# A change to a kernel

A Trainium2 kernel in raw Bass. Each change is traced through the code before it is run; then its result is given, and at the end why.

## The inputs

From the reference program:

~~~python
D_MODEL = 1024
BATCH = 1
SEQ = 128
DEPTH = 2
DEC_BATCH = 1
DEC_SEQ = 512
PAST_LEN = 128
GRID_W = 64
N_MIXERS = 2
N_DA = (DEPTH + 1) // 2
N_ML = DEPTH // 2
DA_HEADS = 8
DA_DK = 64
DA_DV = 2 * DA_DK
DA_QK = DA_HEADS * 2 * DA_DK
DA_V = DA_HEADS * DA_DV
ML_HEADS = 4
ML_DK = D_MODEL // 2 // ML_HEADS
ML_DV = D_MODEL // ML_HEADS
ML_QK = ML_HEADS * ML_DK
ML_V = ML_HEADS * ML_DV
ML_GATES = 2 * 2 * ML_HEADS
ML_IN = 2 * ML_QK + 2 * ML_V + ML_GATES
ML_CHUNK = 64
CONV_W = 3
D_FF = 2816
Q_BLOCK = 128
ROPE_THETA = 10000.0
ALPHA = (2 * DEPTH) ** 0.25
BETA = (8 * DEPTH) ** -0.25
EPS = 1e-5
kernel_name = 'hybrid_diffattn_mlstm_dit_step'
~~~

The reference program's inputs, by name, type and shape:

~~~text
x_prompt: float32 [1, 128, 1024]
x_sample: float32 [1, 512, 1024]
c: float32 [1, 1024]
cache_k: float32 [1, 1, 128, 8, 2, 64]
cache_v: float32 [1, 1, 128, 8, 128]
state_C: float32 [1, 1, 2, 4, 128, 256]
state_n: float32 [1, 1, 2, 4, 128]
state_m: float32 [1, 1, 2, 4]
c_ctx: float32 [1024]
ada_w: float32 [2, 1024, 6144]
ada_b: float32 [2, 6144]
ln_g: float32 [2, 2, 1024]
ln_b: float32 [2, 2, 1024]
da_w_qkv: float32 [1, 1024, 3072]
da_lam: float32 [1, 4, 64]
da_subln: float32 [1, 128]
da_w_o: float32 [1, 1024, 1024]
ml_w_in: float32 [1, 1024, 3088]
ml_conv_w: float32 [1, 3, 1024]
ml_conv_b: float32 [1, 1024]
ml_b_gate: float32 [1, 16]
ml_norm_w: float32 [1, 4, 256]
ml_w_out: float32 [1, 1024, 1024]
ffn_w_up: float32 [2, 1024, 5632]
ffn_conv_w: float32 [2, 3, 5632]
ffn_conv_b: float32 [2, 5632]
ffn_w_down: float32 [2, 2816, 1024]
~~~

## The kernel

This version passes the check below. Parts that the changes do not touch are left out, as marked.

~~~python
import math
from contextlib import ExitStack
import numpy as np
import concourse.bass as bass
from concourse import mybir
F32 = mybir.dt.float32
F32R = mybir.dt.float32r
ALU = mybir.AluOpType
ACT = mybir.ActivationFunctionType
AX = mybir.AxisListType
P = 128
D = 1024
KT = D // P
CTX, LAT = 128, 512
PAST = 128
C0, L0 = 0, CTX
TP = CTX + LAT
HALF = TP // 2
DFF = 2816
GH = DFF // P // 2
WMAX = GH * P
DA_HEADS, DK = 8, 64
ML_HEADS, MDK, MDV = 4, 128, 256
# ... lines 24 to 27 left out
LAM_INIT = 0.8 - 0.6 * math.exp(-0.3 * 0)
QSCALE = DK ** -0.5
# ... lines 30 to 35 stand in the diff
RUN = 7
PAD = 30
# ... lines 38 to 52 left out
U_QKV = 0
U_WO = U_QKV + 3 * DA_HEADS
# ... lines 55 to 69 left out
PART = {1: ((HALF, TP, 1),), 0: ((C0, L0, 0), (L0, HALF, 1))}
PIECES = ((0, 0, L0, 0, 0), (0, L0, HALF, L0, 1), (1, 0, HALF, HALF, 1))
SPANS = ((C0, C0 + CTX, 0), (L0, L0 + LAT, 1))
def _turn_uses():
    order = []
# ... lines 75 to 87 stand in the diff
def _ml_uses():
    order = [("a", 0), ("a", 1), ("g", 0)]
    for h in range(ML_HEADS):
        if h:
            order += [("a", 2 * h + 1), ("t", 5 * h - 1)]
        order += [("k", h), ("t", 5 * h)]
# ... lines 94 to 105 left out
    if what in "qk":
# ... lines 107 to 112 left out
def hybrid_step(nc, a, o):
    ctx = ExitStack()
    with ctx:
        def sb(name, shape, dt=F32, scope=ctx):
            return scope.enter_context(nc.sbuf_tensor(name, shape, dt))
        def ps(name, shape, scope=ctx):
            return scope.enter_context(nc.psum_tensor(name, shape, F32))
        def sem(name):
            return ctx.enter_context(nc.semaphore(name))
# ... lines 122 to 137 left out
        nst = sb("nst", [P, 2, ML_HEADS])
        mst = sb("mst", [P, 1])
# ... lines 140 to 148 stand in the diff
            fus = [sb(f"fus{k}", [P, TP], F32, s) for k in range(2)]
            fcv = [sb(f"fcv{k}", [P, TP], F32, s) for k in range(2)]
# ... lines 151 to 153 left out
            with ExitStack() as g:
                wnh = [sb(f"wnh{k}", [P, D], F32R, g) for k in range(2)]
# ... lines 156 to 176 stand in the diff
            Ah = sb("Ah", [P, 5, LAT], F32R, s)
            Al = sb("Al", [P, 5, LAT], F32R, s)
# ... lines 179 to 184 stand in the diff
            lamp = sb("lamp", [P, 2, DK], F32, s)
        with ExitStack() as s:
# ... lines 187 to 215 left out
            with ExitStack() as g:
# ... lines 217 to 219 left out
            hO = sb("hO", [P, 2, TP], F32, s)
            sig = sb("sig", [P, 2, TP], F32, s)
# ... lines 222 to 227 stand in the diff
            st_va = ps("st_va", [P, 2, 512], s)
        with ExitStack() as s:
            pspare = ps("pspare", [P, 2, 512], s)
            pmod = [ps(f"pmod{k}", [P, 4, 2 * RUN], s) for k in range(2)][::-1]
            prow = [ps(f"prow{k}", [P, 512], s) for k in range(2)]
        with ExitStack() as s:
            pspare2 = ps("pspare2", [P, 2, 512], s)
            pfrow = ps("pfrow", [P, 512], s)
# ... lines 236 to 244 left out
        vec_in, const_in, rope_in, ckv_in, swapped = (
            sem(n) for n in ("vec_in", "const_in", "rope_in", "ckv_in", "swapped"))
        w_landed = [sem(f"w_landed{k}") for k in range(2)]
        w_hi, w_lo = sem("w_hi"), sem("w_lo")
        mlast_done = sem("mlast_done")
        part_used, part_hi, part_lo = sem("part_used"), sem("part_hi"), sem("part_lo")
        tile_done = sem("tile_done")
        pj_copied = sem("pj_copied")
        pj_added = sem("pj_added")
        aw_landed = [sem(f"aw_landed{k}") for k in range(AS)]
        xin = [sem(f"xin{j}") for j in range(KT)]
# ... lines 256 to 261 stand in the diff
        row_copied, row_turned = sem("row_copied"), sem("row_turned")
        cond_ready, cond_padded, ones_ready = sem("cond_ready"), sem("cond_padded"), sem("ones_ready")
        h32_ready, h_hi, h_ready = sem("h32_ready"), sem("h_hi"), sem("h_ready")
        o_ready, x_ready = sem("o_ready"), sem("x_ready")
        mu_done, musq_ready, sq_ready, ss_ready, va_done, var_ready, rstd_ready, rstd_psum, xn_ready = (
            sem(n) for n in ("mu_done", "musq_ready", "sq_ready", "ss_ready", "va_done", "var_ready", "rstd_ready",
                             "rstd_psum", "xn_ready"))
        half_done, half_added, sx_half, ss_half, hh_hi, hh_lo = (
            sem(n) for n in ("half_done", "half_added", "sx_half", "ss_half", "hh_hi", "hh_lo"))
        conv_ready, silu_ready, prod_ready, g_hi, g_ready = (
            sem(n) for n in ("conv_ready", "silu_ready", "prod_ready", "g_hi", "g_ready"))
        out_done, y_ready = sem("out_done"), sem("y_ready")
        lam_prod, lam_exp = sem("lam_prod"), sem("lam_exp")
        sc_done, nmax_ready, exp_ready, att_ready = (sem(n) for n in ("sc_done", "nmax_ready", "exp_ready", "att_ready"))
        t_full, t_free = sem("t_full"), sem("t_free")
        at_hi = sem("at_hi")
        roped, qk_hi, qk_ready, v_hi = (sem(n) for n in ("roped", "qk_hi", "qk_ready", "v_hi"))
        kv_out = [sem("k_out"), sem("v_out")]
        ck_split, sc_part = sem("ck_split"), sem("sc_part")
        ckc_hi = sem("ckc_hi")
        o_full, o_free, osq_ready, onorm, rms_ready = (
            sem(n) for n in ("o_full", "o_free", "osq_ready", "onorm", "rms_ready"))
        (wg_in, wg_clear, tri_in, wgh_ready, wg_ready, g_done, g_copied, ax_ready, ln_ready, lf_ready, a_ready, gm_ready, gx_ready,
         gq_ready, ab_ready, mt_full, mt_free, ms_done, ma_ready, mk_ready, me_ready, mat_hi, mo_full, mo_free,
         msq_ready, mrstd, mconv, msilu, mq_hi, ml_split, mc_hi, c0_in, c0_split, mv_full, mv_hi, mv_lo, c_out, mout_done, sig_ready) = (
            sem(n) for n in (
# ... lines 288 to 291 left out
        block = ctx.enter_context(nc.Block())
# ... lines 293 to 298 left out
        def _(sp):
            sp.dma_start(vec[:, :], a["vecs"]).then_inc(vec_in, 16)
            sp.dma_start(ident[:, :], a["mats"][:, 0]).then_inc(const_in, 16)
            def load(src, pair, k, width, first=False):
                if not first:
                    sp.wait_ge(w_lo, 2 * pair + k - 1)
                sp.dma_start(wraw[k][:, 0:width], src).then_inc(w_landed[k], 16)
            def load_ada(units):
                for u in units:
                    if u >= AS:
                        sp.wait_ge(aw_used, u - AS + 1)
                    sp.dma_start(awr[u % AS][:, :, :].rearrange("p a n -> p (a n)"), a["w_ada"][u]).then_inc(aw_landed[u % AS], 16)
            def load_block(n, first=False):
                for k in range(FS):
                    if not first:
                        sp.wait_ge(fw_used, 4 * n + k - 3)
# ... lines 315 to 321 stand in the diff
                loop(sp, n // 2, body)
            def load_pair(w, base, i, width, at):
# ... lines 324 to 330 stand in the diff
                for b in range(P // half):
                    c = b ^ 1
                    sp.dma_start(sx[half * b:half * (b + 1), 0:LAT], h32t[half * c:half * (c + 1), w, L0:L0 + LAT]).then_inc(swapped, 16)
            load_ada(range(11))
            load_qkv(0)
            load_qkv(1)
            load_ada(range(11, 16))
            for j in range(KT):
# ... lines 339 to 357 stand in the diff
                    b = base + half * (2 * GH + KT)
                    at = (2 * layer + half) * 2 * GH
                    if layer:
                        load_run(a["w_up"], b, 2 * GH, D, at=at)
                    else:
                        for i in range(3):
                            load_pair(a["w_up"], b, i, D, at)
                        if half == 0:
                            sp.wait_ge(tile_done, b + 2)
# ... lines 367 to 374 left out
            sp.dma_start(wgf[:, :, :], a["w_gate"]).then_inc(wg_in, 16)
            sp.dma_start(trm[:, :, :], a["mats"][:, 4:6]).then_inc(tri_in, 16)
# ... lines 377 to 380 left out
            sp.dma_start(o["state_n"], nst[:, :, :].rearrange("p d h -> p (d h)")).then_inc(out_done, 16)
            for d in range(2):
                sp.dma_start(o["state_m"][4 * d:4 * d + 4].rearrange("(a c) -> a c", c=1), mst[32 * d:32 * d + 4, :]).then_inc(out_done, 16)
            for i, c in enumerate(HALVES):
                for n, j in enumerate(ORDER if i else range(KT)):
                    sp.wait_ge(y_ready, KT * i + n + 1)
                    sp.dma_start(o["yT"][:, j, cols_of(c)], X[:, j, cols_of(c)]).then_inc(out_done, 16)
# ... lines 388 to 392 left out
        def _(pool):
# ... lines 394 to 508 left out
        def _(pe):
            mm = nc.tensor.matmul
# ... lines 511 to 535 left out
            def first_pair(pair, ready, base, inst, js=FULL, reads=((), ())):
                for j in js:
                    pe.wait_ge(h_hi, KT * inst + j + 1)
                    for k in range(2):
                        tile(pair, k, [j], pairs=2, read=reads[k], terms=(0, 1))
# ... lines 541 to 548 stand in the diff
                        g = 32 * ((2 * kp + r) % 4)
                        last = mm(out[g:g + 32, :], conds[:, 2 * kp + r, PAD - 2 * b:PAD - 2 * b + 32], bufs[u % len(bufs)][:, r, :],
                                  start=(b == 0 and kp < 2), stop=(b == n - 1 and kp >= 2))
# ... lines 552 to 566 stand in the diff
                    last = mm(pfmod[:, q, :], frow[:, q * P:(q + 1) * P], pick[:, :], start=True, stop=True)
                last.then_inc(frow_turned, 1)
            def mean_stats(n, i):
# ... lines 570 to 573 left out
                mm(st_mu[:, c, 0:HALF], mean_w[:, :], sx[:, cols_of(c)], start=True, stop=True).then_inc(mu_done, 1)
            def square_stats(n, i):
                c = HALVES[i]
                pe.wait_ge(ss_half, 2 * n + i + 1)
                mm(st_va[:, c, 0:HALF], mean_w[:, :], ss[:, cols_of(c)], start=True, stop=True).then_inc(va_done, 1)
# ... lines 579 to 608 left out
            def ffn(layer, base, n):
                for half in range(2):
# ... lines 611 to 620 left out
                        up(1)
                    if layer:
# ... lines 623 to 630 stand in the diff
                        up(9)
                        ffn_turn(half)
# ... lines 633 to 649 left out
            pe.wait_ge(cond_padded, 1)
# ... lines 651 to 653 left out
            def qkv(v, ks):
                tile(v // 2, v % 2, ks)
            def scores(h, st):
# ... lines 657 to 661 left out
                if i == 4:
                    pe.wait_ge(qk_ready, 2 * h + 2)
# ... lines 664 to 677 left out
                last.then_inc(sc_done, 1)
            def t_wait(use):
                if use > 0:
                    pe.wait_ge(t_free, use)
            def turn(h, st):
                idx = 5 * h + st
                pe.wait_ge(att_ready, idx + 1)
                t_wait(USE["t", idx])
                for c in range(1 if st == 0 else 5):
                    last = nc.tensor.transpose(psT[:, :, :].rearrange("p a b -> p (a b)")[:, c * P:(c + 1) * P],
                                               pr[idx % 2][:, 0, c * P:(c + 1) * P], ident[:, :])
# ... lines 689 to 695 stand in the diff
                    last = mm(psO[:, 0:CTX], v_[par][:, 5, :], t_[:, :], start=(n == 0), stop=(n == 2))
                last.then_inc(o_full, 1)
            def values_lat(h):
                par = h % 2
                pe.wait_ge(t_free, USE["t", 5 * h + 4] + 1)
                pe.wait_ge(o_free, 2 * h + 1)
                for c in range(5):
                    for n, (v_, t_) in enumerate(((Vh, Ah), (Vh, Al), (Vl, Ah))):
                        last = mm(psO[:, :], v_[par][:, c, :], t_[:, c, :], start=(c == 0 and n == 0),
                                  stop=(c == 4 and n == 2))
                last.then_inc(o_full, 1)
            def rms(h):
                pe.wait_ge(osq_ready, h + 1)
                t_wait(USE["r", h])
                for c in range(2):
# ... lines 711 to 717 stand in the diff
                    last = nc.tensor.transpose(psT[:, :, :].rearrange("p a b -> p (a b)")[:, c * P:(c + 1) * P],
# ... lines 719 to 794 stand in the diff
                for j in ks:
                    pe.wait_ge(h_hi, KT + j + 1)
                    tile(U_WO // 2, k, [j], pairs=2, read=(pj_added, 2), terms=(0, 1))
                    pe.wait_ge(o_ready, j + 1)
                    tile(U_WO // 2, k, [j], pairs=2, terms=(2,))
# ... lines 800 to 920 left out
            def m_head(h):
                prev, last = h > 0, h + 1 == ML_HEADS
# ... lines 923 to 1024 left out
        def _(act):
# ... lines 1026 to 1031 left out
            def evac(pair, k, dst, pairs=1):
                act.wait_ge(tile_done, 2 * pair + k + 1)
                nc.scalar.copy(dst.rearrange("p (a b) -> p a b", a=2), pj[k if pairs == 2 else 0][:, :, 0:HALF]
                               ).then_inc(pj_copied, 1)
# ... lines 1036 to 1156 left out
            def build(j):
# ... lines 1158 to 1163 left out
                nc.scalar.copy(Hh[:, j, :], h32[j % 2][:, :]).then_inc(h_hi, 1)
# ... lines 1165 to 1169 left out
            def load_cache(h):
                if h > 0:
                    act.wait_ge(ck_split, h)
                act.dma_start(ckv[:, 0, :], a["cache_kT"][h]).then_inc(ckv_in, 16)
                act.dma_start(ckv[:, 1, :], a["cache_v"][h]).then_inc(ckv_in, 16)
            def exps(h, st):
                idx = 5 * h + st
                act.wait_ge(nmax_ready, idx + 1)
                w = CTX if st == 0 else LAT + PAST
                for m in range(2):
                    last = fn(pr[idx % 2][:, m, 0:w], psS[:, 640 * m:640 * m + w], ACT.Exp, bias=sm[:, 2 + m:3 + m],
                              scale=QSCALE, accum_out=sm[:, 4 + m:5 + m])
                last.then_inc(exp_ready, 1)
            def turned(h, st):
                act.wait_ge(t_full, USE["t", 5 * h + st] + 1)
                if st == 0:
                    nc.scalar.copy(Aph[:, :], psT[:, 0, 0:CTX]).then_inc(at_hi, 1)
                else:
                    i = QT[st]
                    nc.scalar.copy(Ah[:, :, i * P:(i + 1) * P], psT[:, :, :].rearrange("p a b -> p (a b)")[:, 0:5 * P].rearrange(
                        "p (c q) -> p c q", c=5)).then_inc(at_hi, 1)
            def unit_split(v, guard=True):
                split(v // 2, v % 2, guard=guard)
# ... lines 1193 to 1205 stand in the diff
                act.dma_start(o_[n], dst[:, C0:C0 + CTX]).then_inc(kv_out[which], 16)
            def q_hi(n):
                act.wait_ge(roped, 2 * n + 1)
                nc.scalar.copy(Qh[n % 2][:, :], h32[0][:, :]).then_inc(qk_hi, 1)
            def cache_hi(n):
                act.wait_ge(ckv_in, 32 * (n + 1))
                nc.scalar.copy(Kh[n % 2][:, L0 + LAT:KW], ckv[:, 0, :])
                nc.scalar.copy(Vh[n % 2][:, 4, :], ckv[:, 1, :]).then_inc(ckc_hi, 1)
            def k_hi(n):
                act.wait_ge(roped, 2 * n + 2)
                nc.scalar.copy(Kh[n % 2][:, 0:L0 + LAT], h32[1][:, 0:L0 + LAT]).then_inc(qk_hi, 1)
            def values_hi(h):
                act.wait_ge(t_full, USE["v", h] + 1)
                t = psT[:, :, :].rearrange("p a b -> p (a b)")[:, 0:5 * P].rearrange("p (c q) -> p c q", c=5)
                nc.scalar.copy(Vh[h % 2][:, 0:4, :], t[:, 0:4, :])
                nc.scalar.copy(Vh[h % 2][:, 5, :], t[:, 4, :]).then_inc(v_hi, 1)
            def output_hi(src, done, tiles, per=1):
                for j in tiles:
                    act.wait_ge(done, j // per + 1)
                    nc.scalar.copy(Hh[:, j, :], src[:, j, :]).then_inc(h_hi, 1)
            def o_out(h, span, w):
                act.wait_ge(o_full, 2 * h + w + 1)
                nc.scalar.copy(O32[:, h, span[0]:span[1]], psO[:, 0:span[1] - span[0]]).then_inc(o_free, 1)
            def o_square(h):
                act.drain()
                fn(ss[:, :], O32[:, h, :], ACT.Square).then_inc(osq_ready, 1)
            def rms(h):
                act.wait_ge(t_full, USE["r", h] + 1)
                fn(rs[:, :, :], psT[:, :, 0:HALF], ACT.Ln, scale=1.0 / P, bias=EPS).then_inc(t_free, 1)
# ... lines 1235 to 1284 stand in the diff
            load_cache(0)
            copy_q(0)
            copy_kv(0, 0, h32[1])
            unit_split(2)
# ... lines 1289 to 1299 stand in the diff
            o_square(DA_HEADS - 1)
            rms(DA_HEADS - 1)
            part_split(U_WO, 0)
            output_hi(O32, onorm, (KT - 1,))
            acc_tiles(U_WO, 0, D, parted=True)
# ... lines 1305 to 1400 left out
            def m_head(h):
                prev, last = h > 0, h + 1 == ML_HEADS
# ... lines 1403 to 1508 left out
        def _(dve):
# ... lines 1510 to 1512 left out
            def add_bias(pm, t0, n):
                pm4 = pm[:, :, 0:2 * n].rearrange("p q (b m) -> p b q m", m=2)
                m4 = mods[:, t0:t0 + 4 * n, :].rearrange("p (b q) m -> p b q m", q=4)
                b4 = vec[:, V_ADAB + t0:V_ADAB + t0 + 4 * n].rearrange("p (b q) -> p b q", q=4)
# ... lines 1517 to 1528 stand in the diff
            def pad_cond(t):
                nc.vector.memset(t[:, :, :], 0.0)
                dve.drain()
                dve.wait_ge(cond_ready, 1)
                nc.vector.tensor_copy(t[:, :, PAD:PAD + 2], cond[:, :, :]).then_inc(cond_padded, 1)
            def build_lo(j):
                dve.wait_ge(h_hi, j + 1)
                tt(Hl[:, j, :], h32[j % 2][:, :], Hh[:, j, :].bitcast(F32), ALU.subtract).then_inc(h_ready, 1)
# ... lines 1537 to 1677 left out
            def ffn(layer, base):
                for half in range(2):
# ... lines 1680 to 1684 left out
                    def body(i):
                        for k in range(2):
                            f, c = fus[k], fcv[k]
                            dve.wait_ge(pj_copied, copied + 2 * i + k + 1)
# ... lines 1689 to 1695 left out
                        gh, gl = (g[:, bass.ds(i, 1), :].rearrange("p a t -> p (a t)") for g in (Gh, Gl))
                        tt(gl, fpr[:, :], gh.bitcast(F32), ALU.subtract).then_inc(g_ready, 1)
# ... lines 1698 to 1705 stand in the diff
                            body(i)
                        dve.wait_ge(frow_turned, half + 1)
                        add_bias(pfmod, 4 * (NB + RUN * half), RUN)
# ... lines 1709 to 1714 left out
                            coefficients((1, 1))
                    gated(b + 2 * GH, layer * NMOD + 5 * KT, half == 1)
# ... lines 1717 to 1723 stand in the diff
                tt(pick[:, :], pick[:, :], ident[:, g:g + 2 * RUN], ALU.add)
            copy_rows(0)
            dve.wait_ge(row_turned, 1)
            add_bias(pmod[0], 0, 4)
# ... lines 1728 to 1740 left out
            def nmax(h, st):
                dve.wait_ge(sc_done, 5 * h + st + 1)
                w = CTX if st == 0 else LAT + PAST
                s_ = psS[:, 0:2 * (LAT + PAST)].rearrange("p (m k) -> p m k", m=2)[:, :, 0:w]
                nc.vector.tensor_reduce(sm[:, 0:2], s_, AX.X, ALU.max)
                dve.drain()
                ts(sm[:, 2:4], sm[:, 0:2], -QSCALE, None, ALU.mult).then_inc(nmax_ready, 1)
            def combine(h, st):
# ... lines 1749 to 1759 left out
            def turned(h, st):
                dve.wait_ge(at_hi, 5 * h + st + 1)
                if st == 0:
                    tt(Apl[:, :], psT[:, 0, 0:CTX], Aph[:, :].bitcast(F32), ALU.subtract).then_inc(t_free, 1)
                else:
                    i = QT[st]
                    t = psT[:, :, :].rearrange("p a b -> p (a b)")[:, 0:5 * P].rearrange("p (c q) -> p c q", c=5)
                    tt(Al[:, :, i * P:(i + 1) * P], t, Ah[:, :, i * P:(i + 1) * P].bitcast(F32), ALU.subtract).then_inc(t_free, 1)
            def rotate(which, n):
# ... lines 1769 to 1774 left out
                tt(x, x, sx[:, 0:LAT], ALU.add).then_inc(roped, 1)
                dve.drain()
            def q_lo(n):
                dve.wait_ge(qk_hi, 2 * n + 1)
                tt(Ql[n % 2][:, :], h32[0][:, :], Qh[n % 2][:, :].bitcast(F32), ALU.subtract).then_inc(qk_ready, 1)
            def k_lo(n):
                par = n % 2
                dve.wait_ge(ckc_hi, n + 1)
                tt(Kl[par][:, L0 + LAT:KW], ckv[:, 0, :], Kh[par][:, L0 + LAT:KW].bitcast(F32), ALU.subtract)
                tt(Vl[par][:, 4, :], ckv[:, 1, :], Vh[par][:, 4, :].bitcast(F32), ALU.subtract).then_inc(ck_split, 1)
                dve.wait_ge(qk_hi, 2 * n + 2)
                tt(Kl[par][:, 0:L0 + LAT], h32[1][:, 0:L0 + LAT], Kh[par][:, 0:L0 + LAT].bitcast(F32),
                   ALU.subtract).then_inc(qk_ready, 1)
            def values_lo(n):
                par = n % 2
                dve.wait_ge(v_hi, n + 1)
                t = psT[:, :, :].rearrange("p a b -> p (a b)")[:, 0:5 * P].rearrange("p (c q) -> p c q", c=5)
                tt(Vl[par][:, 0:4, :], t[:, 0:4, :], Vh[par][:, 0:4, :].bitcast(F32), ALU.subtract)
                tt(Vl[par][:, 5, :], t[:, 4, :], Vh[par][:, 5, :].bitcast(F32), ALU.subtract).then_inc(t_free, 1)
            def normalise(h):
                dve.wait_ge(rms_ready, h + 1)
# ... lines 1796 to 1830 stand in the diff
            rotate("k", 0)
# ... lines 1832 to 1840 stand in the diff
            normalise(DA_HEADS - 1)
            coefficients((0, 0), mod(0, 3), mod(0, 4))
            dve.wait_ge(x_scaled, KT)
            gated(U_WO, 2 * KT, True)
            for w in range(2):
                dve.wait_ge(kv_out[w], 16 * DA_HEADS)
# ... lines 1847 to 2032 left out
            def m_head(h):
                prev, last = h > 0, h + 1 == ML_HEADS
# ... lines 2035 to 2109 left out
def _layout(x):
# ... lines 2111 to 2115 left out
    order = [[t for j in range(h * GH, (h + 1) * GH) for t in (j, 2 * GH + j)] for h in range(2)]
    pick = lambda v, h: cols(v)[:, order[h]]
# ... lines 2118 to 2163 left out
~~~

## The check

Each version is built for the chip and then run in the instruction-level simulator with its race detector on. The run must end, and the outputs must be finite and agree with the reference within bounds. A version can fail by a data race, a semaphore race, a deadlock, NaN or inf, wrong values, a read of memory that it has not written, or a refusal by the build. The simulator fills memory that was never written with NaN and refuses most reads of bytes that still belong to an earlier tile.

## Change 1, to the kernel above

~~~diff
--- before.py
+++ after.py
@@ -30,6 +30,7 @@
 KSCALE = MDK ** -0.5
 NMOD = 6 * KT
 NB = 10
+NP = 6
 NF = DEPTH * NMOD // 4 - NB
 AS = 11
 FS = 4
@@ -75,13 +76,24 @@
     for h in range(DA_HEADS):
         if h:
             order.append(("t", 5 * h - 1))
-        order += [("v", h), ("t", 5 * h), ("t", 5 * h + 1), ("t", 5 * h + 2), ("t", 5 * h + 3)]
+        if h == DA_HEADS - 1:
+            order.append(("v", h))
+        order += [("t", 5 * h), ("t", 5 * h + 1), ("t", 5 * h + 2), ("t", 5 * h + 3)]
+        if h < DA_HEADS - 1:
+            order.append(("v", h))
         if h:
             order.append(("r", h - 1))
     order += [("t", 5 * DA_HEADS - 1), ("r", DA_HEADS - 1)]
     return {u: n for n, u in enumerate(order)}
 USE = _turn_uses()
 QT = (4, 0, 1, 2, 3)
+def _qkv_unit(what, h):
+    if what == "q":
+        return 3 * h - 1 if h else 0
+    if what == "k":
+        return 3 * h if h else 1
+    return min(3 * h + 4, 3 * DA_HEADS - 1)
+QKV_ORDER = [at for _, at in sorted((_qkv_unit(what, h), 3 * h + c) for h in range(DA_HEADS) for c, what in enumerate("qkv"))]
 GROWS = 100
 GR = 36
 G_MAX, G_E0, G_MIN, G_WS = 0, 5, 10, 15
@@ -140,9 +152,12 @@
         sx = sb("sx", [P, TP])
         ss = sb("ss", [P, TP])
         rs = sb("rs", [P, 2, HALF])
+        with ExitStack() as g:
+            lwh = sb("lwh", [P, 2, 512], F32, g)
         h32t = sb("h32t", [P, 2, TP])
         h32 = [h32t[:, k, :] for k in range(2)]
         pick = sb("pick", [P, 2 * RUN])
+        condp = sb("condp", [P, KT, PAD + 32])
         with ExitStack() as s:
             Gh = sb("Gh", [P, GH, TP], F32R, s)
             Gl = sb("Gl", [P, GH, TP], F32R, s)
@@ -156,21 +171,21 @@
                 wnl = [sb(f"wnl{k}", [P, D], F32R, g) for k in range(2)]
             fwr = [sb(f"fwr{k}", [P, 2, 512], F32, s) for k in range(FS)]
             frow = sb("frow", [P, 512], F32, s)
-            condf = sb("condf", [P, KT, PAD + 32], F32, s)
         with ExitStack() as s:
             awr = [sb(f"awr{k}", [P, 2, 512], F32, s) for k in range(5)]
             behind = sb("behind", [P, 9448], F32, s)
             awr += [sb(f"awr{k}", [P, 2, 512], F32, s) for k in range(5, AS)]
             arow = sb("arow", [P, 512], F32, s)
-            conda = sb("conda", [P, KT, PAD + 32], F32, s)
         with ExitStack() as s:
             O32 = sb("O32", [P, KT, TP], F32, s)
             v32 = sb("v32", [P, TP], F32, s)
-            Qh = [sb(f"Qh{k}", [P, TP], F32R, s) for k in range(2)]
-            Ql = [sb(f"Ql{k}", [P, TP], F32R, s) for k in range(2)]
             KW = TP + PAST
-            Kh = [sb(f"Kh{k}", [P, KW], F32R, s) for k in range(2)]
-            Kl = [sb(f"Kl{k}", [P, KW], F32R, s) for k in range(2)]
+            with ExitStack() as g:
+                lwq = sb("lwq", [P, 2, 512], F32, g)
+            Qh, Ql = map(list, zip(*[(sb(f"Qh{k}", [P, TP], F32R, s), sb(f"Ql{k}", [P, TP], F32R, s)) for k in range(2)]))
+            with ExitStack() as g:
+                lwk = sb("lwk", [P, 2, 512], F32, g)
+            Kh, Kl = map(list, zip(*[(sb(f"Kh{k}", [P, KW], F32R, s), sb(f"Kl{k}", [P, KW], F32R, s)) for k in range(2)]))
             Vh = [sb(f"Vh{k}", [P, 6, P], F32R, s) for k in range(2)]
             Vl = [sb(f"Vl{k}", [P, 6, P], F32R, s) for k in range(2)]
             pr = [sb(f"pr{k}", [P, 2, LAT + PAST], F32, s) for k in range(2)]
@@ -179,6 +194,7 @@
             Aph = sb("Aph", [P, CTX], F32R, s)
             Apl = sb("Apl", [P, CTX], F32R, s)
             rope = sb("rope", [P, 2, LAT], F32, s)
+            lwr = [rope, lwq, lwk, lwh]
             ckv = sb("ckv", [P, 2, P], F32, s)
             sm = sb("sm", [P, 16], F32, s)
             lam = sb("lam", [P, 8], F32, s)
@@ -222,6 +238,8 @@
             hOt = [hO[:, k, :] for k in range(2)]
             gr = [O32m[0:GR, k, :] for k in range(6)]
         pj = [ps(f"pj{k}", [P, 2, 512]) for k in range(1)]
+        lrow = pj[0][:, 0, :]
+        lmod = pj[0][:, 1, 0:32].rearrange("p (q w) -> p q w", q=4)
         with ExitStack() as s:
             pj.append(ps("pj1", [P, 2, 512], s))
             st_mu = ps("st_mu", [P, 2, 512], s)
@@ -256,6 +274,9 @@
         fw_landed = [sem(f"fw_landed{k}") for k in range(FS)]
         fw_used, frow_copied, frow_turned = sem("fw_used"), sem("frow_copied"), sem("frow_turned")
         mods_ready = sem("mods_ready")
+        lw_landed = [sem(f"lw_landed{k}") for k in range(4)]
+        lw_used, lrow_copied, lrow_turned, lmods_ready = (
+            sem(n) for n in ("lw_used", "lrow_copied", "lrow_turned", "lmods_ready"))
         mur_ready, side_ready = sem("mur_ready"), sem("side_ready")
         coef_ready, x_scaled = sem("coef_ready"), sem("x_scaled")
         aw_used = sem("aw_used")
@@ -315,7 +336,19 @@
                     sp.dma_start(fwr[k][:, :, :].rearrange("p a n -> p (a n)"), a["w_ada"][bass.ds(4 * NB + 4 * n + k, 1)].rearrange(
                         "a p n -> p (a n)")).then_inc(fw_landed[k], 16)
             def load_qkv(v):
-                load(a["w_qkv"][v], v // 2, v % 2, D, first=v < 2)
+                load(a["w_qkv"][QKV_ORDER[v]], v // 2, v % 2, D, first=v < 2)
+            def load_last():
+                for u in range(4 * (NB - NP)):
+                    if u == 0:
+                        sp.wait_ge(roped, 2 * DA_HEADS)
+                    elif u < 3:
+                        sp.wait_ge(sc_done, 5 * (DA_HEADS - 1))
+                    elif u == 3:
+                        sp.wait_ge(qk_ready, 2 * DA_HEADS)
+                        sp.wait_ge(kv_out[0], 16 * DA_HEADS)
+                    else:
+                        sp.wait_ge(lw_used, u - 3)
+                    sp.dma_start(lwr[u % 4][:, :, :].rearrange("p a n -> p (a n)"), a["w_ada"][4 * NP + u]).then_inc(lw_landed[u % 4], 16)
             def load_run(w, base, n, width, at=0):
                 def body(i):
                     load_pair(w, base, i, width, at)
@@ -324,7 +357,7 @@
                 for k in range(2):
                     load(w[bass.ds(2 * i + k + at, 1)].rearrange("a p n -> p (a n)"), base // 2 + i, k, width)
             def swap(n, w):
-                sp.wait_ge(pj_copied, 3 * n + w + 1)
+                sp.wait_ge(pj_copied, _qkv_unit("qk"[w], n) + 1)
                 if 2 * n + w > 0:
                     sp.wait_ge(roped, 2 * n + w)
                 half = DK // 4
@@ -339,19 +372,23 @@
                 sp.dma_start(X[:, j, :], a["xT"][:, j]).then_inc(xin[j], 16)
             load_qkv(2)
             load_qkv(3)
-            load_ada(range(16, 27))
+            load_ada(range(16, 4 * NP))
             sp.dma_start(rope[:, :, :], a["rope"]).then_inc(rope_in, 16)
             swap(0, 0)
-            load_ada(range(27, 35))
             swap(0, 1)
-            load_ada(range(35, 39))
             load_qkv(4)
-            load_ada(range(39, 4 * NB))
             load_qkv(5)
+            swap(1, 0)
             for v in range(6, U_WO + 2):
-                load(a["w_qkv"][v] if v < U_WO else a["w_wo"][v - U_WO], v // 2, v % 2, D)
-                if v % 3 < 2:
-                    swap(v // 3 - 1, v % 3)
+                if v < U_WO:
+                    load_qkv(v)
+                else:
+                    load(a["w_wo"][v - U_WO], v // 2, v % 2, D)
+                if v % 3 == 0:
+                    swap(v // 3 - 1, 1)
+                elif v % 3 == 2 and v < U_WO - 1:
+                    swap(v // 3, 0)
+            load_last()
             load_run(a["w_wo"], U_WO + 2, KT - 2, D, at=2)
             def load_ffn(layer, base):
                 for half in range(2):
@@ -541,8 +578,8 @@
                     pe.wait_ge(ready, base + j + 1)
                     for k in range(2):
                         tile(pair, k, [j], pairs=2, terms=(2,))
-            def block(b, n, out, conds, bufs, landed, used, at):
-                for kp in range(4):
+            def block(b, n, out, conds, bufs, landed, used, at, kps=range(4)):
+                for kp in kps:
                     u = at + kp
                     pe.wait_ge(landed[u % len(bufs)], 16 * (u // len(bufs) + 1))
                     for r in range(2):
@@ -552,15 +589,25 @@
                     last.then_inc(used, 1)
             def ada_block(n):
                 k = 0 if n < 4 else 1
-                block(n - 4 * k, 6 if k else 4, prow[k], conda, awr, aw_landed, aw_used, 4 * n)
+                block(n - 4 * k, NP - 4 if k else 4, prow[k], condp, awr, aw_landed, aw_used, 4 * n)
+            def last_blocks(pieces):
+                for p in pieces:
+                    if p == 0:
+                        pe.wait_ge(pj_copied, 3 * DA_HEADS)
+                    block(p // 2, NB - NP, lrow, condp, lwr, lw_landed, lw_used, 4 * (p // 2), range(2 * (p % 2), 2 * (p % 2) + 2))
+            def last_turn():
+                pe.wait_ge(lrow_copied, 1)
+                for q in range(4):
+                    last = mm(lmod[:, q, :], v32[:, L0 + q * P:L0 + (q + 1) * P], pick[:, 0:8], start=True, stop=True)
+                last.then_inc(lrow_turned, 1)
             def ada_turn(k):
                 pe.wait_ge(row_copied, k + 1)
-                w = 12 if k else 8
+                w = 2 * (NP - 4) if k else 8
                 for q in range(4):
                     last = mm(pmod[k][:, q, 0:w], arow[:, q * P:(q + 1) * P], pick[:, 0:w], start=True, stop=True)
                 last.then_inc(row_turned, 1)
             def ffn_block(n):
-                block(n % RUN, RUN, pfrow, condf, fwr, fw_landed, fw_used, 4 * n)
+                block(n % RUN, RUN, pfrow, condp, fwr, fw_landed, fw_used, 4 * n)
             def ffn_turn(half):
                 pe.wait_ge(frow_copied, half + 1)
                 for q in range(4):
@@ -623,8 +670,6 @@
                         with pe.Fori(2, GH) as i:
                             up(i)
                     else:
-                        if half == 0:
-                            pe.wait_ge(cond_padded, 2)
                         for i in range(2, 2 + RUN):
                             up(i)
                             ffn_block(RUN * half + i - 2)
@@ -689,7 +734,7 @@
                 last.then_inc(t_full, 1)
             def values_ctx(h):
                 par = h % 2
-                pe.wait_ge(t_free, USE["t", 5 * h] + 1)
+                pe.wait_ge(t_free, max(USE["t", 5 * h], USE["v", h]) + 1)
                 if h > 0:
                     pe.wait_ge(o_free, 2 * h)
                 for n, (v_, t_) in enumerate(((Vh, Aph), (Vh, Apl), (Vl, Aph))):
@@ -711,7 +756,7 @@
                     last = mm(psT[:, c, 0:HALF], ones[:, :], ss[:, c * HALF:(c + 1) * HALF], start=True, stop=True)
                 last.then_inc(t_full, 1)
             def turn_v(h):
-                pe.wait_ge(pj_copied, 3 * h + 3)
+                pe.wait_ge(pj_copied, _qkv_unit("v", h) + 1)
                 t_wait(USE["v", h])
                 for c in range(5):
                     col = L0 + c * P if c < 4 else C0
@@ -719,76 +764,77 @@
                                                v32[:, col:col + P], ident[:, :])
                 last.then_inc(t_full, 1)
             def head(h):
-                nxt, nxt2, prev, last = h + 1 < DA_HEADS, h + 2 < DA_HEADS, h > 0, h + 1 == DA_HEADS
-                q, k, v, q2 = (3 * h + 3 + c for c in range(4))
+                prev = h > 0
+                q, k, v, q2 = (3 * h + 2 + c for c in range(4))
+                scores(h, 0)
+                qkv(q, [7])
+                if prev:
+                    turn(h - 1, 4)
+                qkv(k, [0, 1])
+                if prev:
+                    values_lat(h - 1)
+                scores(h, 1)
+                qkv(k, [2, 3, 4])
+                turn(h, 0)
+                qkv(k, [5, 6])
+                scores(h, 2)
+                qkv(k, [7])
+                turn(h, 1)
+                qkv(v, [0, 1, 2, 3])
+                scores(h, 3)
+                qkv(v, [4])
+                turn(h, 2)
+                qkv(v, [5, 6, 7])
+                scores(h, 4)
+                qkv(q2, [0])
+                turn(h, 3)
+                qkv(q2, [1, 2, 3])
+                turn_v(h)
+                qkv(q2, [4, 5])
+                if prev:
+                    rms(h - 1)
+                qkv(q2, [6])
+                values_ctx(h)
+            def last_head(h):
                 def wo(ks):
                     for j in ks:
                         pe.wait_ge(o_ready, j + 1)
                         done = tile(U_WO // 2, 0, [j], pairs=2)
                     return done
                 scores(h, 0)
-                if nxt:
-                    qkv(q, [7])
-                if prev:
-                    turn(h - 1, 4)
-                if nxt:
-                    qkv(k, [0, 1])
-                if prev:
-                    values_lat(h - 1)
+                qkv(3 * DA_HEADS - 1, [7])
+                turn(h - 1, 4)
+                last_blocks([0, 1])
+                values_lat(h - 1)
                 scores(h, 1)
                 turn_v(h)
-                if nxt:
-                    qkv(k, [2, 3, 4])
+                last_blocks([2, 3])
                 turn(h, 0)
-                if nxt:
-                    qkv(k, [5, 6])
-                if last:
-                    wo([0, 1])
+                last_blocks([4])
                 scores(h, 2)
-                if nxt:
-                    qkv(k, [7])
+                last_blocks([5])
                 turn(h, 1)
                 values_ctx(h)
-                if nxt:
-                    qkv(v, [0, 1, 2, 3])
-                if last:
-                    wo([2, 3])
+                last_blocks([6, 7])
                 scores(h, 3)
-                if nxt:
-                    qkv(v, [4])
                 turn(h, 2)
-                if nxt:
-                    qkv(v, [5, 6, 7])
-                if last:
-                    wo([4])
+                last_turn()
                 scores(h, 4)
-                if nxt2:
-                    qkv(q2, [0])
+                pe.wait_ge(lmods_ready, 1)
+                wo([0])
                 turn(h, 3)
-                if last:
-                    wo([5]).then_inc(part_used, 1)
-                if nxt2:
-                    qkv(q2, [1, 2, 3])
-                if prev:
-                    rms(h - 1)
-                if nxt2:
-                    qkv(q2, [4, 5, 6])
+                wo([1, 2, 3])
+                rms(h - 1)
+                wo([4, 5]).then_inc(part_used, 1)
             first_pair(0, h_ready, 0, 0)
             ada_block(4)
+            qkv(2, [0, 1])
             ada_block(5)
-            qkv(2, [0, 1, 2, 3])
-            ada_block(6)
-            qkv(2, [4, 5, 6, 7])
-            qkv(3, [0, 1])
-            ada_block(7)
-            qkv(3, [2, 3])
-            ada_block(8)
-            qkv(3, [4, 5])
-            ada_block(9)
-            qkv(3, [6])
+            qkv(2, [2, 3, 4, 5, 6])
             ada_turn(1)
-            for h in range(DA_HEADS):
+            for h in range(DA_HEADS - 1):
                 head(h)
+            last_head(DA_HEADS - 1)
             def out_unit(k, ks):
                 if k:
                     pe.wait_ge(exp_ready, 5 * DA_HEADS)
@@ -1193,13 +1239,14 @@
             def copy_q(n):
                 if n > 0:
                     act.wait_ge(qk_ready, 2 * n - 1)
-                evac(3 * n // 2, 3 * n % 2, h32[0][:, :])
+                v = _qkv_unit("q", n)
+                evac(v // 2, v % 2, h32[0][:, :])
             def copy_kv(n, which, dst):
                 if n > 0:
                     act.wait_ge(kv_out[which], 16 * n)
                     if which == 0:
                         act.wait_ge(qk_ready, 2 * n)
-                v = 3 * n + 1 + which
+                v = _qkv_unit("kv"[which], n)
                 evac(v // 2, v % 2, dst[:, :], pairs=2 if v == 1 else 1)
                 act.drain()
                 o_ = o["cache_kT"] if which == 0 else o["cache_vT"]
@@ -1235,50 +1282,58 @@
                 act.drain()
                 fn(rs[:, :, :], rs[:, :, :], ACT.Exp, scale=-0.5).then_inc(rms_ready, 1)
             def head(h):
-                nxt, prev, last = h + 1 < DA_HEADS, h > 0, h + 1 == DA_HEADS
-                k, v, q2, k2 = (3 * h + 4 + c for c in range(4))
-                if nxt:
-                    copy_q(h + 1)
+                prev = h > 0
+                copy_q(h + 1)
                 if prev:
                     turned(h - 1, 4)
                 exps(h, 0)
-                if nxt:
-                    unit_split(v)
-                else:
-                    act.wait_ge(tile_done, 3 * DA_HEADS)
-                    output_hi(O32, onorm, (0, 1))
+                unit_split(3 * h + 4)
                 if prev:
                     o_out(h - 1, (L0, L0 + LAT), 1)
-                values_hi(h)
                 exps(h, 1)
                 turned(h, 0)
                 if prev:
                     o_square(h - 1)
-                if nxt:
-                    load_cache(h + 1)
-                    copy_kv(h + 1, 0, h32[1])
-                else:
-                    output_hi(O32, onorm, (2, 3))
+                load_cache(h + 1)
+                copy_kv(h + 1, 0, h32[1])
+                turned(h, 1)
+                exps(h, 2)
+                q_hi(h + 1)
+                unit_split(3 * h + 5)
+                turned(h, 2)
+                exps(h, 3)
+                cache_hi(h + 1)
+                copy_kv(h, 1, v32)
+                k_hi(h + 1)
+                turned(h, 3)
+                exps(h, 4)
+                values_hi(h)
+                unit_split(3 * h + 6)
+                if prev:
+                    rms(h - 1)
+                o_out(h, (C0, C0 + CTX), 0)
+            def last_head(h):
+                copy_kv(h, 1, v32)
+                turned(h - 1, 4)
+                exps(h, 0)
+                unit_split(U_WO + 1)
+                o_out(h - 1, (L0, L0 + LAT), 1)
+                values_hi(h)
+                exps(h, 1)
+                turned(h, 0)
+                o_square(h - 1)
+                act.wait_ge(tile_done, 3 * DA_HEADS)
+                output_hi(O32, onorm, (0, 1))
                 turned(h, 1)
                 exps(h, 2)
                 o_out(h, (C0, C0 + CTX), 0)
-                if nxt:
-                    q_hi(h + 1)
-                    unit_split(q2)
-                else:
-                    output_hi(O32, onorm, (4, 5))
+                output_hi(O32, onorm, (2, 3))
                 turned(h, 2)
                 exps(h, 3)
-                if nxt:
-                    cache_hi(h + 1)
-                    copy_kv(h + 1, 1, v32)
-                    k_hi(h + 1)
+                output_hi(O32, onorm, (4, 5))
                 turned(h, 3)
                 exps(h, 4)
-                if nxt:
-                    unit_split(k2)
-                if prev:
-                    rms(h - 1)
+                rms(h - 1)
             nc.scalar.preload_act_table_set("natural_log_exp_and_others")
             act.wait_ge(lam_prod, 1)
             fn(lam[:, 2:4], lam[:, 0:2], ACT.Exp).then_inc(lam_exp, 1)
@@ -1289,11 +1344,10 @@
             unit_split(3)
             q_hi(0)
             cache_hi(0)
-            copy_kv(0, 1, v32)
             k_hi(0)
-            unit_split(4)
-            for h in range(DA_HEADS):
+            for h in range(DA_HEADS - 1):
                 head(h)
+            last_head(DA_HEADS - 1)
             turned(DA_HEADS - 1, 4)
             output_hi(O32, onorm, (DA_HEADS - 2,))
             o_out(DA_HEADS - 1, (L0, L0 + LAT), 1)
@@ -1517,12 +1571,17 @@
                 last = tt(m4, pm4, b4[:, :, :, None].to_broadcast([P, n, 4, 2]), ALU.add)
                 if t0 == 16:
                     last.then_inc(mods_ready, 1)
+                if t0 == 4 * NP:
+                    last.then_inc(lmods_ready, 1)
                 dve.drain()
             def copy_rows(k):
-                dve.wait_ge(aw_used, 4 * NB if k else 16)
+                dve.wait_ge(aw_used, 4 * NP if k else 16)
                 if k:
                     dve.wait_ge(row_turned, 1)
                 nc.vector.tensor_copy(arow[:, :], prow[k][:, :]).then_inc(row_copied, 1)
+            def copy_last():
+                dve.wait_ge(lw_used, 4 * (NB - NP))
+                nc.vector.tensor_copy(v32[:, L0:L0 + LAT], lrow).then_inc(lrow_copied, 1)
             def copy_block(half):
                 dve.wait_ge(fw_used, 4 * RUN * (half + 1))
                 nc.vector.tensor_copy(frow[:, :], pfrow[:, :]).then_inc(frow_copied, 1)
@@ -1698,8 +1757,6 @@
                     if layer:
                         loop(dve, GH, body)
                     else:
-                        if half == 0:
-                            pad_cond(condf)
                         loop(dve, 9, body)
                         copy_block(half)
                         with dve.Fori(9, GH) as i:
@@ -1717,7 +1774,7 @@
             nc.vector.memset(xa[:, :], 0.0).then_inc(pj_added, 1)
             nc.vector.memset(xb[:, :], 0.0).then_inc(pj_added, 1)
             dve.wait_ge(const_in, 16)
-            pad_cond(conda)
+            pad_cond(condp)
             tt(pick[:, :], ident[:, 0:2 * RUN], ident[:, 32:32 + 2 * RUN], ALU.add)
             for g in (64, 96):
                 dve.drain()
@@ -1796,35 +1853,51 @@
                 stt(out=O32[:, h, :], in0=O32[:, h, :], scalar=lam[:, 6:7], in1=rs[:, :, :].rearrange("p a b -> p (a b)"),
                     op0=ALU.mult, op1=ALU.mult).then_inc(onorm, 1)
             def head(h):
-                nxt, prev = h + 1 < DA_HEADS, h > 0
-                if prev:
+                if h > 0:
                     combine(h - 1, 4)
                 nmax(h, 0)
                 if h > 1:
                     normalise(h - 2)
-                if prev:
+                if h > 0:
                     turned(h - 1, 4)
                 combine(h, 0)
                 nmax(h, 1)
-                values_lo(h)
                 turned(h, 0)
-                if nxt:
-                    rotate("q", h + 1)
+                rotate("q", h + 1)
                 combine(h, 1)
                 nmax(h, 2)
                 turned(h, 1)
                 combine(h, 2)
                 nmax(h, 3)
                 turned(h, 2)
-                if nxt:
-                    rotate("k", h + 1)
+                rotate("k", h + 1)
                 combine(h, 3)
                 nmax(h, 4)
-                if nxt:
-                    q_lo(h + 1)
+                q_lo(h + 1)
                 turned(h, 3)
-                if nxt:
-                    k_lo(h + 1)
+                k_lo(h + 1)
+                values_lo(h)
+            def last_head(h):
+                combine(h - 1, 4)
+                nmax(h, 0)
+                normalise(h - 2)
+                turned(h - 1, 4)
+                combine(h, 0)
+                nmax(h, 1)
+                values_lo(h)
+                turned(h, 0)
+                combine(h, 1)
+                nmax(h, 2)
+                turned(h, 1)
+                combine(h, 2)
+                nmax(h, 3)
+                copy_last()
+                turned(h, 2)
+                combine(h, 3)
+                nmax(h, 4)
+                dve.wait_ge(lrow_turned, 1)
+                add_bias(lmod, 4 * NP, NB - NP)
+                turned(h, 3)
             dve.wait_ge(rope_in, 16)
             rotate("q", 0)
             q_lo(0)
@@ -1832,9 +1905,10 @@
             k_lo(0)
             copy_rows(1)
             dve.wait_ge(row_turned, 2)
-            add_bias(pmod[1], 2 * KT, 6)
-            for h in range(DA_HEADS):
+            add_bias(pmod[1], 2 * KT, NP - 4)
+            for h in range(DA_HEADS - 1):
                 head(h)
+            last_head(DA_HEADS - 1)
             combine(DA_HEADS - 1, 4)
             normalise(DA_HEADS - 2)
             turned(DA_HEADS - 1, 4)
~~~

### Trace

1. The hunks, in order.
 - `NP = 6`; `_turn_uses` moves `("v", h)` after the fourth turn, except for head 7.
 - `_qkv_unit` and `QKV_ORDER` reorder the 24 QKV units.
 - SBUF: `lwh`, `lwq`, `lwk` overlay later tiles, `condp` replaces `conda` and `condf`, and `lwr` is a four-slot list.
 - PSUM: `lrow` and `lmod` are views of `pj[0]`.
 - New semaphores: `lw_landed[4]`, `lw_used`, `lrow_copied`, `lrow_turned`, `lmods_ready`.
 - SP: `load_qkv` permutes, `load_last` is new, `swap` waits on `_qkv_unit`, and the load loop places the swaps differently.
 - PE: `block` takes `kps`; `last_blocks`, `last_turn`, a shorter `ada_block` sequence, a new `head` and `last_head`; one `cond_padded` wait goes.
 - ACT and DVE: new unit numbers, `head`, `last_head`, `copy_last`; `pad_cond` now runs once.

2. Is `QKV_ORDER` a permutation? Queries take 0, 2, 5, 8, 11, 14, 17, 20. Keys take 1, 3, 6, 9, 12, 15, 18, 21. Values take 4, 7, 10, 13, 16, 19, 22, and head 7 gives min(25, 23) = 23. All of 0 to 23 appear once, so the list has 24 entries.

3. Does ACT copy units in that order, since `pj_copied` is counted? Before the heads come units 0 and 1. Head 0 copies `copy_q(1)` = 2, `copy_kv(1, 0)` = 3, `copy_kv(0, 1)` = 4. Head 3 copies 11, 12, 13. Head 6 copies 20, 21, 22, and `last_head` copies 23. The counts behind `_qkv_unit(...) + 1` are right.

4. Does PE produce the units in the same order? The prologue does unit 2 tiles 0 to 6 and `head(0)` finishes it with `qkv(q, [7])`, q = 3h+2 = 2. Head 0 then does 3, 4 and 5 up to tile 6. Head 6 does 20 tail, 21, 22, 23 up to tile 6; `last_head` does `qkv(3 * DA_HEADS - 1, [7])`. ACT splits 2 and 3 first, then 3h+4, 3h+5, 3h+6: head 6 splits 22, 23, 24, and `last_head` splits 25. Nothing is skipped.

5. psT turn order. PE in `head(h)` issues turn(h-1,4), turns 0 to 3, `turn_v(h)`, `rms(h-1)`; `_turn_uses` lists the same. Head 7 has turn(6,4), v, turns 0 to 3, r 6 in both. ACT's `values_hi` and DVE's `values_lo` sit at the matching places. `values_ctx` waits for `max(USE["t", 5 * h], USE["v", h]) + 1`, which covers both the transposed scores and Vl. The turn chain agrees.

6. Now the SP stream, with U_WO = 3 * 8 = 24. Outside the loop: `swap(0, 0)`, `swap(0, 1)`, `swap(1, 0)`. The loop is v = 6 to 25.
 - v = 6: v % 3 == 0, `swap(1, 1)`.
 - v = 8: `elif v % 3 == 2 and v < U_WO - 1`, 8 < 23, `swap(2, 0)`.
 - v = 9: `swap(2, 1)`.
 - v = 14: `swap(4, 0)`; v = 15: `swap(4, 1)`.
 - v = 20: 20 < 23, `swap(6, 0)`; v = 21: `swap(6, 1)`.
 - v = 23: v % 3 == 2, but 23 < 23 is false, so no swap.
 - v = 24: `swap(7, 1)`. v = 25: 25 % 3 == 1, none.
 The second component 0 is thus reached for n = 0, 1 and 2 to 6.

7. Is `swap(7, 0)` issued anywhere else? The printed SP lines hold no other call, and `load_last` has none. The removed loop gave it at v = 24, through `swap(v // 3 - 1, v % 3)` = (7, 0), and (7, 1) at v = 25. So the new loop leaves out the query swap of head 7.

8. Is that swap needed? In `head(6)`, ACT runs `copy_q(7)` and DVE runs `rotate("q", 7)`, since the loop is `range(DA_HEADS - 1)` and the call is unconditional. `rotate` reads `sx[:, 0:LAT]`, which a swap fills. PE's head 7 scores need that rotated query. It is not a dead transfer.

9. What does SP do next? At v = 24 it calls `swap(7, 1)`: `sp.wait_ge(pj_copied, _qkv_unit("k", 7) + 1)` = 22, then `sp.wait_ge(roped, 2 * n + w)` = 15. `roped` rises once per `rotate`: heads 0 to 6 give 14, and the fifteenth increment is that of `rotate("q", 7)`. SP therefore cannot issue `swap(7, 1)` until DVE has rotated query 7.

10. Can `rotate("q", 7)` proceed? Each swap is P // half = 128 // 16 = 8 DMAs, each adding 16 to `swapped`: 128 per swap. Fourteen swaps leave 14 * 128 = 1792. The wait inside `rotate` is in lines left out; `swapped` is the semaphore made for this order, and a count covering the fifteenth swap is 1920. With that, DVE waits for 1920, SP waits for `roped` 15, and neither moves.

11. Does anything stall or clash in earlier heads? In head 1, `load(8)` needs `w_lo` 7, meaning units 0 to 6 split; unit 6 is split at the end of head 0. `swap(2, 0)` needs `pj_copied` 6, met by `copy_q(2)` at the start of head 1, and `roped` 4. `load(9)` needs `w_lo` 8, met by `unit_split(3h+4)` = 7 before DVE's `rotate("k", 2)`. The middle heads flow.

12. The overlays `lwq`, `lwk`, `lwh` and `rope` are written by `load_last`, which starts with `sp.wait_ge(roped, 2 * DA_HEADS)` = 16. That stands after the blocked swap, so its possible hazards lie beyond the stall. `lrow` and `lmod` in `pj[0]` are likewise used only in `last_head`.

13. `condp` takes 8 * 62 * 4 = 1984 bytes per partition outside the scoped regions, while `conda` and `condf` of the same size leave two of them. Whether the attention scope sets the peak cannot be formed from the printed lines. `pad_cond(condp)` runs before any block, and PE keeps its `cond_padded` wait for 1; the removed wait for 2 went with the removed second padding, so neither count is orphaned.

14. Weighing: the bookkeeping of units, turns and splits agrees, but the bound `v < U_WO - 1` drops one swap that head 7 depends on. The forecast is a circular wait in head 6 between SP on `roped` 15 and DVE on `swapped`, certain on every schedule given a counted `swapped` wait. A weaker alternative is a race on `sx` if the unseen wait were looser.

Verdict before the run: it deadlocks (chance of passing: 3 in 100).

### Result

The version deadlocked.

~~~text
DeadlockException: Deadlock detected!
simulate(): machine quiescent with 14 timeline(s) still parked — deadlock:
  Core 0: DVE waits for SP, SP waits for DVE.
  The program has branches, so an instruction said to be still to come may never run.
  Core 0: DVE is stuck at I-14083 (TensorTensor, kernel.py:1828): swapped (Sem104) is 1792 and must be >= 1920. SP I-289 (DMACopy, kernel.py:366) would add 16, but SP is stuck at it; 7 more instructions would add to it.
  Core 0: SP is stuck at I-289 (DMACopy, kernel.py:366): roped (Sem197) is 14 and must be >= 15. DVE I-14086 (TensorTensor, kernel.py:1832) would add 1, but comes 3 instructions after I-14083, where DVE is stuck; 1 more instruction would add to it.
  Core 0: PL is stuck at I-900 (TensorTensor, kernel.py:437): w_hi (Sem107) is 23 and must be >= 24. ACT I-11932 (TensorCopy, kernel.py:1077)
~~~

## Trying a fix

Steps 6, 7, 9 and 10 found it. DVE's `swapped` 1792 of 1920 is `rotate("q", 7)` lacking `swap(7, 0)`; SP's `roped` 14 of 15 is `swap(7, 1)`. PL's `w_hi` line is cut. The bound `v < U_WO - 1` must admit v = 23.

~~~diff
--- before.py
+++ after.py
@@ -387,5 +387,5 @@
                 if v % 3 == 0:
                     swap(v // 3 - 1, 1)
-                elif v % 3 == 2 and v < U_WO - 1:
+                elif v % 3 == 2 and v < U_WO:
                     swap(v // 3, 0)
             load_last()
~~~

At v = 23 SP now issues `swap(7, 0)`; its waits, `pj_copied` 21 and `roped` 14, are met before `rotate("q", 7)`, and `swapped` can reach 1920, then 2048 after `swap(7, 1)`. Unit 23's load needs `w_lo` 22, reached at the end of head 5. No space is added. The risk is what the stall hid: `load_last`, its overlays and the reuse of `pj[0]`. Their printed waits appear sufficient, so passing is likely. Chance of passing: 84 in 100.

The patched version passed the check.

The run confirms that the patched version ends and agrees with the reference in the simulator; it was not run on a chip. The patch cures the fault: it restores the missing transfer, removes no wait and gives up no part of the change. The pass reached `load_last` and its overlays and found no race there, but no run tested their waits one by one.

## Why change 1 failed

A wait for a count can pass only if the increments that make up that count do not themselves stand behind the wait. The rule comes from the code's waits and the message. Before the change, the load loop issued head 7's query swap one iteration ahead of its key swap. A chip would hang too (not run): the Trainium skill's page on debugging hangs names unsatisfiable semaphore waits as a cause.

The trace in hindsight. The forecast was right, and steps 6 to 10 decided it.

Step 10 rested on the left-out wait inside `rotate` and inferred its count; the message confirms that value. This settles step 14's weaker alternative, a race on `sx` under a looser wait: the wait is counted. The failing run stopped before the overlays of step 12; the patched version ran through them and passed. On step 13, the build accepted the program with `condp`, though which scope sets the peak stays open.

To carry over. When a software-pipelined load loop is reordered, list every index each guarded call reaches, the last one included, and compare it with the counted waits of the consumer; here the bound dropped only the last head's query swap.
